# A change to a kernel

A Trainium2 kernel in raw Bass. Each change is traced through the code before it is run; then its result is given, and at the end why.

## The inputs

From the reference program:

~~~python
D_MODEL = 1024
BATCH = 1
SEQ = 512
DEPTH = 1
MEM_LEN = 256
EPS = 1e-6
S5_WIDTH = 512
S5_GROUP = 16
S5_GROUPS = S5_WIDTH // S5_GROUP
S5_STATE = 64
SGU_WIDTH = 1024
SGU_HEADS = 8
SGU_HEAD_DIM = SGU_WIDTH // SGU_HEADS
CHUNK = 128
XATTN_HEADS = 4
XATTN_HEAD_DIM = D_MODEL // XATTN_HEADS
D_FF = ((8 * D_MODEL // 3 + 255) // 256) * 256
OFF_U = S5_WIDTH
OFF_V = OFF_U + SGU_WIDTH
OFF_GA = OFF_V + SGU_WIDTH
OFF_GB = OFF_GA + D_MODEL
IN_COLS = OFF_GB + D_MODEL
DEPTH_2 = 2
HEAD_DIM = 64
BLOCK = 128
ROPE_THETA = 10000.0
FOX_HEADS = 8
DSA_HEADS = 8
IDX_HEADS = 4
IDX_DIM = 64
DSA_TOPK_MAX = 256
RET_HEADS = 8
SWA_Q_HEADS = 8
SWA_KV_HEADS = 2
SWA_WINDOW = 128
N_BRANCH = 4
BRANCH_WIDTH = 8 * HEAD_DIM
D_FF_2 = 2816
CONV_WIDTH = 3
N_IN = sum(COL_SIZES)
_drawn_inputs = setup_inputs
def setup_inputs(seed=0):
    out = dict(first_inputs(seed))
    for name, value in second_inputs(seed + 1).items():
        if name != "x":
            out[name + "_2"] = value
    return out
def setup_inputs(seed=0):
    import zlib
    import numpy as np
    out = dict(_drawn_inputs(seed))
    spreads = {}
    factors = {'s5_lam_re': 64.0,
     'sgu_ln_g': 6.073,
     'sgu_ln_b': 6.312,
     'sgu_bias': 3.577,
     'xattn_norm_g': 8.0,
     'mem_norm_g': 6.455,
     'forget_bias_2': 31.544,
     'ret_norm_2': 5.306,
     'attn_sinks_2': 59.47,
     'conv_b_2': 4.88,
     'final_norm_2': 7.737,
     'ffn_norm_g': 6.608,
     'ffn_norm_2': 3.678}
    for name, (base, spread) in spreads.items():
        noise = np.random.default_rng([zlib.crc32(name.encode()), seed]).standard_normal(out[name].shape)
        drawn = base * np.exp(spread * noise) if base else spread * noise
        out[name] = __import__('jax').numpy.asarray(drawn.astype(out[name].dtype))
    for name, factor in factors.items():
        out[name] = (out[name] * factor).astype(out[name].dtype)
    return out
~~~

## The kernel

This version passes the check below. Parts that the changes do not touch are left out, as marked.

~~~python
from contextlib import ExitStack
import numpy as np
import concourse.bass as bass
from concourse import mybir
ALU = mybir.AluOpType
ACT = mybir.ActivationFunctionType
F32 = mybir.dt.float32
F32R = mybir.dt.float32r
AXX = mybir.AxisListType.X
P = 128
T = 512
NB = T // P
# ... lines 13 to 40 left out
SPLITS = 4
# ... lines 42 to 50 left out
         [(f"{s}{n}b", u, 1) for n in range(4) for s, u in (("gt", 8), ("br", 4))],
         [("wo0", 8, 1), ("wo1", 8, 1)],
         [(f"up{g}", 8, 2) for g in range(NG)] + [("dn0", 22, 1), ("dn1", 22, 1)]]
def pad_units(parts):
    n = sum((p[1] if p[0] == "loop" else 1) * sum(u for _, u, dmas in (p[2] if p[0] == "loop" else p) if dmas)
            for p in parts)
    return parts + [[(None, -n % SLOTS, 0)]]
PRIMED = 1
PRODUCTS = ("P1", "P5", "P6", "P2", "P7", "P3", "P4")
QUADS = ("A11", "A21", "A22", "A12")
QUAD_READ = {"A11": 5, "A21": 5, "A22": 7, "A12": 6}
QUAD_SEEN = {"A11": 1, "A21": 2, "A22": 2, "A12": 4}
class Ring:
    def __init__(self):
        self.slot, self.split, self.before, self.landed, self.units = {}, {}, {}, {}, {}
        self.room, self.split_room = {}, {}
        self.quad_landed, self.quad_room, self.product_room = {}, {}, {}
        at = before = 0
        pieces, owner, split_owner = [0] * SLOTS, [0] * SLOTS, [0] * SPLITS
        seen, quad_owner, spare_owner = [0] * SLOTS, [0] * 4, 0
        stages = [("a", 0, pad_units(FIRST))] + [("b", l, pad_units(LAYER)) for l in range(LAYERS)]
        for stage, l, parts in stages:
            for part in parts:
                reps, body = (part[1], part[2]) if part[0] == "loop" else (1, part)
                for i in range(reps):
                    for name, units, dmas in body:
                        if name and not dmas:
                            key, n = (stage + name, l), int(name[2:]) - 2
                            self.units[stage + name] = units
                            for c, quad in enumerate(QUADS):
                                s = c + 4 * (n % 2)
                                pieces[s] += 64
                                self.quad_landed[key + (quad,)] = pieces[s]
                                space = max(owner[2 * c], owner[2 * c + 1]) if n % 2 else quad_owner[c]
                                self.quad_room[key + (quad,)] = max(space, seen[s])
                                seen[s] = before + QUAD_SEEN[quad]
                                if n % 2:
                                    owner[2 * c] = owner[2 * c + 1] = before + QUAD_READ[quad]
                                else:
                                    quad_owner[c] = before + QUAD_READ[quad]
                            for j in range(units):
                                buffer = (units * n + j + 2) % 3
                                room = max(split_owner[2 * buffer:2 * buffer + 2]) if buffer < 2 else spare_owner
                                self.before[(stage + name, j, l, i)] = before
                                self.product_room[key + (j,)] = room
                                before += 1
                                if buffer < 2:
                                    split_owner[2 * buffer] = split_owner[2 * buffer + 1] = before
                                else:
                                    spare_owner = before
                            continue
                        for u in range(units):
                            s, p = at % SLOTS, at % SPLITS
                            at += 1
                            if name is None:
                                continue
                            key = (stage + name, u)
                            pieces[s] += 16 * dmas
                            assert self.slot.setdefault(key, s) == s
                            self.split[key] = p
                            self.units[stage + name] = units
                            self.before[key + (l, i)] = before
                            self.landed[key + (l, i)] = pieces[s]
                            self.room[key] = max(self.room.get(key, -SLOTS), max(owner[s], seen[s]) - before)
                            self.split_room[key] = max(self.split_room.get(key, -SLOTS), split_owner[p] - before)
                            before += 1
# ... lines 117 to 123 stand in the diff
            ("out", 3, 40), ("turn_y", 3, 42), ("end", 0, 48)]
S5_UNITS = [(name, u) for name in ("azv0", "azv1", "azu0", "azu1", "aga0", "agb0") for u in range(8)]
TAPS_ASKED = {16: 0, 24: 1, 33: 2, 41: 3}
JOBS_FIRST = ["gain=0", "x0=1", "x1=0", "xa=1", "s5col=0", "s5C=0", "hx0=0",
              "zv0=0", "zv1=0", "zu0=0", "zu1=0", "ga0=0", "gb0=0"] + \
             [f"{task}{q}=1" for task, q, _ in S5_STEPS[:-1]] + \
             ["wsT=1", "glu=0", "ga1=1", "sv0=0", "sv1=1", "pa0=0", "pa1=1", "memT=0", "pb0=1",
              "gb1=0", "ss_mem=1", "pb1=1",
              "wo0=0", "wo1=1", "wk0=0", "ss_xa=1", "wk1=1", "wv0=0", "wv1=1", "wq0=0", "wq1=1",
              "xs0=0", "xs1=0", "xt0=0", "xt1=0", "xv0=0", "xv1=0", "xs2=0", "xs3=0", "xt2=0", "xt3=0", "xv2=0", "xv3=0",
              "xo0=1", "xo1=0", "up0=1", "ss_ff=0"] + [f"up{g}={1 - g % 2}" for g in range(1, NG)] + ["dn0=0", "vecs=1", "dn1=1"]
JOBS_LAYER = ["mix1=0", "ss_at=1", "mix2=1", "qB=0", "ix1=1", "ix2=1", "ix3=1", "lf=1", "qA=1", "kA=0", "vA=1",
              "ft=0", "qC=0", "kC=0", "vC=0", "qD=0", "gC=0", "gt0a=0", "tC=0", "gt1a=0", "gt2a=0",
              "br0a=0", "br1a=1", "br2a=0", "gt3a=1", "br3a=0"] + \
             [f"{s}{n}b" for n in range(4) for s in ("gt", "br")] + ["wo0=1", "wo1=0", "up0=1", "ss_ff=0"] + [f"up{g}={1 - g % 2}" for g in range(1, NG)]
JOBS_DOWN = [["dn0=0", "vecs=1", "dn1=1"], ["dn0=0", "out0=0", "dn1=1", "ss_fin=0"]]
PAIRS = 4
ATTEND = [(br, i, b) for br in ("fox", "dsa") for i in range(PAIRS) for b in (3, 1, 2, 0)]
SLIDE = [("swa", i, b) for i in range(PAIRS) for b in (3, 1, 2, 0)]
STEPS = ATTEND + SLIDE
AHEAD = 3
TILE_AT = {3: 0, 1: 1024, 2: 1536, 0: 2304}
def keys_of(s):
    br, _, b = STEPS[s]
    if br != "swa":
        return 0, (b + 1) * P
    return (0, P) if b == 0 else ((b - 1) * P, 2 * P)
def turns_of(s):
    return 1 if keys_of(s)[1] <= 2 * P else 2
def turns_before(s):
    return sum(turns_of(x) for x in range(s))
TURNS = turns_before(len(STEPS))
OUTS = {"fox": 0, "dsa": PAIRS, "ret": 2 * PAIRS, "swa": 3 * PAIRS}
ALL_OUTS = 4 * PAIRS
class Weave:
    def __init__(self, names, first, steps, taken):
        self.units = [(name, u) for name, n in names for u in range(n)]
        self.first, self.its = first, list(range(-AHEAD, steps + 1))
        self.taken = {it: taken(it) for it in self.its}
        assert sum(self.taken.values()) == len(self.units)
        self.steps = steps
    def begun(self, it):
        return sum(self.taken[x] for x in self.its if x < it)
    def at(self, it):
        return self.units[self.begun(it):self.begun(it) + self.taken[it]]
    def has(self, it):
        return 0 <= it < self.steps
WEAVE_A = Weave([("bqC", 8), ("bkC", 8), ("bvC", 8), ("bqD", 8), ("bgC", 8)], 0, len(ATTEND),
                lambda it: 2 if it <= 2 else 1 if it < len(ATTEND) - 1 else 0)
WEAVE_S = Weave([("bgt0a", 8), ("bgt1a", 8), ("bgt2a", 8), ("bbr0a", 4)], len(ATTEND), len(SLIDE),
                lambda it: 0 if it == 2 else 1 if it in (-1, 1) or 7 <= it < 15 else 2)
TURN_C = 1
STACK_A = {9: ("dsa", 0), 11: ("dsa", 1), 17: ("dsa", 2), 21: ("dsa", 3)}
STACK_S = {-2: ("swa", 1), 6: ("swa", 3)}
BY_BANK_A = ["azv1", "azu0", "azu1", "aga0", "agb0", "aglu"]
BY_BANK_B = ["bkC", "bvC", "bqD", "bgC", "bret", "btC", "bgt1a", "bgt2a", "bbr0a"]
class Jobs:
    def __init__(self):
        self.half, self.before = {}, {}
        last, count = 1, [0, 0]
        for stage, l, jobs in [("a", 0, JOBS_FIRST)] + [("b", l, JOBS_LAYER + JOBS_DOWN[l]) for l in range(LAYERS)]:
            for job in jobs:
                reps, body = job if isinstance(job, tuple) else (1, [job])
                for i in range(reps):
                    for name in body:
                        name, _, forced = name.partition("=")
# ... lines 190 to 207 left out
FIRST_PRODUCTS = 2
# ... lines 209 to 211 left out
def nth_products(stage, g, l=0):
    return g - FIRST_PRODUCTS
# ... lines 214 to 250 left out
def two_blocks(nc, I, out):
    ring, jobs = Ring(), Jobs()
    ds = bass.ds
    with ExitStack() as ctx:
# ... lines 255 to 272 left out
        wH = ctx.enter_context(nc.sbuf_tensor("wH", [P, SPLITS, 512], F32R))
        wL = ctx.enter_context(nc.sbuf_tensor("wL", [P, SPLITS, 512], F32R))
# ... lines 275 to 366 left out
        tokens_of.update({name: (token_high[n], token_rest[n]) for n, name in enumerate(("P5", "P6", "P7", "P4"))})
        kept = A(18432, 4, T)
        KEPT = ("P1", "P5", "U2", "U3")
        weight_sums = {"S1": A(26624, 4, half_t), "S2": A(11264, 4, half_t), "S4": A(26624, 4, half_t)}
        BANK = {"P1": 0, "P5": 2, "P6": 0, "P2": 1, "P7": 0, "P3": 2, "P4": 0}
        def quad_at(g, quad):
            c, n = QUADS.index(quad), g - FIRST_PRODUCTS
            return slot[:, 2 * c:2 * c + 2, :].rearrange("p s (k c) -> p (s k) c", k=2) if n % 2 else A(22528 + 1024 * c, 4, half_t)
        def product_whole(g, what):
            if what == "P7":
                return quad_at(g, "A21")
            return weight_sums[{"P5": "S1", "P6": "S2", "P3": "S4"}[what]] if what in ("P5", "P6", "P3") else \
                quad_at(g, {"P1": "A11", "P2": "A12", "P4": "A22"}[what])
        def product_weights(g, what):
            n = (len(PRODUCTS) * (g - FIRST_PRODUCTS) + PRODUCTS.index(what) + 2) % 3
# ... lines 382 to 424 left out
        def done(eng, name, l=0, i=0):
            eng.wait_ge(weights_used, ring.at(ring.before, name, ring.units[name] - 1, l, i) + 1)
        def product_done(eng, name, what, l=0):
            eng.wait_ge(weights_used, ring.at(ring.before, name, PRODUCTS.index(what), l, 0) + 1)
        def product_split(eng, name, what, l=0):
            eng.wait_ge(weights_split, ring.at(ring.before, name, PRODUCTS.index(what), l, 0) + 1)
        def splits_until(eng, name, what, l=0):
            eng.wait_ge(weights_split, ring.at(ring.before, name, PRODUCTS.index(what), l, 0))
        def kept_until(eng, stage, g, what, l=0):
            eng.wait_ge(S["products_kept"], 4 * nth_products(stage, g, l) + KEPT.index(what) + 1)
        def summed_until(eng, stage, g, what, l=0):
            eng.wait_ge(S["weights_summed"], 4 * nth_products(stage, g, l) + int(what[1]))
        def bank_free(name, j, l=0):
            if j == 3:
                return drained[jobs.half[name]], jobs.nth(name, l)
            first = (3 * len(BY_BANK_A) + 3 * len(BY_BANK_B) * l + 3 * BY_BANK_B.index(name)) if name in BY_BANK_B else \
                3 * BY_BANK_A.index(name)
            return S["bank_read"], first + j + 1
        def pair_banks(h):
            return banks(0)[:, h % 2 * 2:h % 2 * 2 + 2, :]
        def plain(eng):
            eng.nop(nofuse=True)
        def read_out(eng, name, l=0, i=0):
            eng.wait_ge(drained[jobs.half[name]], jobs.nth(name, l, i) + 1)
        def lin(w, r0, c0):
            return lambda u: [(slice(0, 512), w[ds(r0 + u * P, P), ds(c0, 512)])]
        block = ctx.enter_context(nc.Block())
        @block.sync
        def _(sp):
            rows = I["x"].rearrange("(b p) d -> p b d", p=P)
            sp.dma_start(vrow[V_MIX:V_MIX + KD, 0, :], I["mix_norm_g"].rearrange("(r p) -> r p", p=P)).then_inc(S["mix_gain_loaded"], 16)
            for b in range(NB):
                sp.dma_start(x_in[:, b, :], rows[:, b, :]).then_inc(S[f"x_loaded{b}"], 16)
            def load(name, pieces, l=0, i=0, units=None):
                for u in units or range(ring.units[name]):
                    s = ring.slot[(name, u)]
                    free = ring.at(ring.before, name, u, l, i) + ring.room[(name, u)]
                    if free > 0:
                        sp.wait_ge(weights_split, free)
                    for cols, src in pieces(u):
                        sp.dma_start(slot[:, s, cols], src).then_inc(landed[s], 16)
            w = I["w_in"]
            load("axa", lin(w, 0, 0), units=range(2))
            for n, key in ((4, "s5_lam_re"), (5, "s5_lam_im")):
                src = I[key].rearrange("(e g a) (b p) -> g e (a b) p", e=8, g=2, a=2, b=2)
                for g in range(2):
                    sp.dma_start(row[32 * g:32 * g + 32, n, :], src[g]).then_inc(S["s5_loaded"], 16)
            src = I["s5_log_step"].rearrange("(e g a) b -> g e (a b)", e=8, g=2, a=2)
            for g in range(2):
                sp.dma_start(row[32 * g:32 * g + 32, 6, 0:1], src[g].unsqueeze(2)).then_inc(S["s5_loaded"], 16)
            load("axa", lin(w, 0, 0), units=range(2, KD))
            b_rows = [I[key].rearrange("(e g j p) c -> g j p e c", e=8, g=2, j=4) for key in ("s5_b_re", "s5_b_im")]
            for n in range(2):
                to = bnat[n].rearrange("p (e j) c -> p e j c", j=4)
                for g in range(2):
                    for j in range(4):
                        sp.dma_start(to[STATE * g:STATE * g + STATE, :, j, :], b_rows[n][g][j]).then_inc(S["s5_b_loaded"], 16)
            woven_cols = {"azv0": 1536, "azv1": 2048, "azu0": 512, "azu1": 1024, "aga0": 2560, "agb0": 3584}
            def spread_taps(q):
                sp.wait_ge(S["s5_taps_ready"], q + 1)
                sp.dma_start(taps_kept[q], tap_rows).then_inc(S["s5_taps_kept"], 16)
                sp.wait_ge(S["s5_taps_kept"], 16 * q + 16)
                if q >= 2:
                    sp.wait_ge(S["s5_out"], q - 1)
                rows = taps_kept[q].rearrange("(x c) w -> c x w", c=CHAN)
                for s in range(CHUNK):
# ... lines 491 to 497 stand in the diff
                if n in TAPS_ASKED:
                    spread_taps(TAPS_ASKED[n])
                load(name, lin(w, 0, woven_cols[name]), units=[u])
            load("aglu", lin(I["s5_w_glu"], 0, 0))
            load("aga1", lin(w, 0, 3072))
            load("apa0", lin(I["w_proj_a"], 0, 0))
            load("apa1", lin(I["w_proj_a"], 0, 512))
            sp.wait_ge(S["sv_done"], 2)
            sp.dma_start(hT[:, :, :], x_kept).then_inc(S["moved"], 16)
            load("apb0", lin(I["w_proj_b"], 0, 0))
            load("agb1", lin(w, 0, 4096))
            load("apb1", lin(I["w_proj_b"], 0, 512))
            for name, key in (("wo", "w_out"), ("wk", "w_k"), ("wv", "w_v"), ("wq", "w_q"), ("xo", "w_xo")):
                for g in range(2):
                    load(f"a{name}{g}", lin(I[key], 0, 512 * g))
            def up(first, second, r0, g):
                return lambda u: [(slice(0, 256), first[ds(r0 + u * P, P), ds(g * 256, 256)]),
                                  (slice(256, 512), second(u, g))]
            def up_a(g):
                return up(I["w_gate"], lambda u, g: I["w_up"][ds(u * P, P), ds(g * 256, 256)], 0, g)
            for g in range(FIRST_PRODUCTS):
                load(f"aup{g}", up_a(g))
            def load_quad(name, quad, src, r0, c0, l=0):
                g = int(name[3:])
                free = ring.quad_room[(name, l, quad)]
                if free > 0:
                    sp.wait_ge(weights_split, free)
                for k in range(4):
                    sp.dma_start(quad_at(g, quad)[:, k, :], src[ds(r0 + k * P, P), ds(c0, half_t)])\
                      .then_inc(landed[QUADS.index(quad) + 4 * ((g - FIRST_PRODUCTS) % 2)], 16)
            done(sp, "axo1")
            for g in range(FIRST_PRODUCTS, NG):
                load_quad(f"aup{g}", "A11", I["w_gate"], 0, g * 256)
                load_quad(f"aup{g}", "A21", I["w_up"], 0, g * 256)
                load_quad(f"aup{g}", "A22", I["w_up"], T, g * 256)
                load_quad(f"aup{g}", "A12", I["w_gate"], T, g * 256)
            def layer_vecs(l):
                if l:
                    sp.wait_ge(S["merged_b"], PRIMED + l * 6)
                seen = S["layer_vecs_loaded"]
                for at, n, key in ((W_AT, 8, "attn_norm_2"), (W_FF, 8, "ffn_norm_2"), (W_RET, 4, "ret_norm_2"), (W_CB, 44, "conv_b_2")):
                    sp.dma_start(vrow[at:at + n, 0, :], I[key][ds(l, 1), :].rearrange("o (r p) -> (o r) p", p=P)).then_inc(seen, 16)
                of_conv = I["conv_w_2"]
                sp.dma_start(vrow[W_C2:W_C2 + 44, 0, :], of_conv[ds(l * 3 + 2, 1), :].rearrange("o (r p) -> (o r) p", p=P)).then_inc(seen, 16)
                sp.dma_start(vrow[0:88, 1, :], of_conv[ds(l * 3, 2), :].rearrange("o (r p) -> (o r) p", p=P)).then_inc(seen, 16)
                sp.dma_start(sink[:, :], I["attn_sinks_2"][ds(l, 1), :].to_broadcast([P, H])).then_inc(seen, 16)
                sp.dma_start(fbias[0:H, :], I["forget_bias_2"][ds(l, 1), :].rearrange("o h -> h o")).then_inc(seen, 16)
            sp.wait_ge(S["s5_turned"], 1)
            layer_vecs(0)
            for g in range(2):
                load(f"adn{g}", lin(I["w_down"], 0, 512 * g))
            w = I["w_in_2"]
            for l in range(LAYERS):
                r = l * D
                def cols(*pieces):
                    def unit(u):
                        at, got = 0, []
                        for c0, n in pieces:
                            got.append((slice(at, at + n), w[ds(r + u * P, P), c0:c0 + n]))
                            at += n
                        return got
                    return unit
                load("bmix1", cols((IDX_Q, 256), (DSA_K, 64), (IDX_K, 64), (SWA_K, 128)), l)
                load("bmix2", cols((FOX_F, 8), (IDX_W, 4), (DSA_V, 64), (SWA_V, 128)), l)
                def partners(name, buf, n):
                    read_out(sp, name, l)
# ... lines 564 to 624 left out
        def _(pe):
# ... lines 626 to 739 left out
            def turn_u(q):
# ... lines 741 to 746 left out
            def turn_v(q):
# ... lines 748 to 766 left out
            def drive(q):
# ... lines 768 to 800 left out
            for task, q, units in S5_STEPS:
                for name, u in S5_UNITS[done_units:units]:
                    if name == "azv0" and u == 0:
                        fill(name)
                    unit(ps[0], name, u, stream, tokens=NB if name[:3] == "azv" else None,
                         into=None if name == "azv0" else lambda j: bank_free(name, j))
                done_units = units
                if task == "plain":
                    turn_plain(q)
                elif task == "turn_u":
                    turn_u(q)
                elif task == "turn_v":
                    turn_v(q)
                elif task == "taps":
                    taps_of(q)
                elif task == "drive":
                    drive(q)
# ... lines 818 to 937 left out
            def seven_products(name, norm, l=0):
# ... lines 939 to 945 left out
                product(name, "P6", o, l)
                product(name, "P2", o, l, fresh=True)
                tokens_summed(norm, 2, l)
                kept_until(pe, stage, g, "U2", l)
# ... lines 950 to 955 left out
            for g in range(FIRST_PRODUCTS, NG):
# ... lines 957 to 1191 left out
        def _(act):
# ... lines 1193 to 1196 left out
            def round_units(name, l, i, units, cols):
                for u in units:
                    s, p = ring.slot[(name, u)], ring.split[(name, u)]
                    act.wait_ge(landed[s], ring.at(ring.landed, name, u, l, i))
                    free = ring.at(ring.before, name, u, l, i) + ring.split_room[(name, u)]
                    if free > 0:
                        act.wait_ge(weights_used, free)
                    act.activation(wH[:, p, 0:cols], slot[:, s, 0:cols], ACT.Copy).then_inc(weights_high, 1)
            def ahead(name, l=0, i=0, cols=512):
                round_units(name, l, i, range(SPLITS), cols)
            def others(name, l=0, i=0, cols=512):
                round_units(name, l, i, range(SPLITS, ring.units[name]), cols)
# ... lines 1209 to 1242 left out
                        round_units(second, l, 0, [4 + (k - 3) // 2], cols)
                round_units(second, l, 0, [7], cols)
            R = [row[0:64, n, :] for n in range(20)]
            def block_squares(b):
                act.wait_ge(S[f"x_loaded{b}"], 16)
                act.activation(x_squares[:, b, :], x_in[:, b, :], ACT.Square, accum_out=token_rms[:, b:b + 1]).then_inc(S["first_squared"], 1)
            def block_root(b):
                act.wait_ge(S["first_squared"], b + 1)
                act.activation(token_rms[:, b:b + 1], token_rms[:, b:b + 1], ACT.Sqrt, bias=eps, scale=1.0 / D).then_inc(S["token_root"], 1)
            act.wait_ge(S["constants_set"], 4)
            act.activation(spare_root, eps, ACT.Sqrt)
            block_squares(0)
            block_squares(1)
            block_root(0)
            block_root(1)
            block_squares(2)
            block_root(2)
            block_squares(3)
            block_root(3)
            round_units("axa", 0, 0, [0, 1], 512)
            read_out(act, "again")
            def first_high(k):
                act.wait_ge(S["x_turned"], k + 1)
                act.activation(nH[:, k, :], banks(jobs.half[f"ax{k // 4}"])[:, k % 4, :], ACT.Copy,
                               scale=vec0[:, V_MIX + k:V_MIX + k + 1]).then_inc(S["early_high"], 1)
            for k in range(4):
                first_high(k)
            act.wait_ge(S["s5_loaded"], 96)
            act.activation(row[0:64, 7, 0:1], row[0:64, 6, 0:1], ACT.Exp).then_inc(S["s5_circle"], 1)
            round_units("axa", 0, 0, [2], 512)
            first_high(4)
            act.wait_ge(S["s5_rows"], 1)
            act.activation(R[0], R[10], ACT.Exp).then_inc(S["s5_circle"], 1)
            round_units("axa", 0, 0, [3], 512)
            for k in range(5, KD):
                first_high(k)
            act.wait_ge(S["s5_rows"], 2)
            link(act.activation(R[11], R[1], ACT.Abs))
            act.activation(R[12], R[1], ACT.Sin, scale=TWO_PI).then_inc(S["s5_circle"], 1)
            act.activation(R[13], R[11], ACT.Sin, bias=half_pi[0:64, :], scale=-TWO_PI).then_inc(S["s5_circle"], 1)
            round_units("axa", 0, 0, [4, 5], 512)
            act.wait_ge(S["s5_turned"], 1)
            h = jobs.half["as5col"]
            for d in range(2):
                act.activation(s5col[:, 0:2, :].rearrange("p n (q d j) -> p n q d j", q=4, d=2)[:, :, :, d, :],
                               ps[h][:, 0:64].rearrange("p (n d q j) -> p n d q j", n=2, d=2, q=4)[:, :, d, :, :], ACT.Copy)
            act.activation(s5col[:, 2:4, :], ps[h][:, 64:128].rearrange("p (n x) -> p n x", n=2), ACT.Copy).then_inc(S["s5_col"], 1)
            evac(vec0[:, V_MEM:], ps[h][:, T + V_MEM:T + V_ROWS], h)
            act.wait_ge(S["s5_col"], 1)
            link(act.activation(s5col[:, 5, :], s5col[:, 0, :], ACT.Exp, scale=8.0))
            act.wait_ge(S["s5_lam_args"], 1)
            link(act.activation(lam_size, lam_size, ACT.Exp))
            act.wait_ge(S["s5_lam_args"], 2)
            act.activation(lam_whole, lam[0], ACT.Identity, bias=rounder).then_inc(S["s5_lam_parts"], 1)
            round_units("axa", 0, 0, [6, 7], 512)
            act.wait_ge(S["s5_turned"], 2)
            h = jobs.half["as5C"]
            for n in range(2):
                for d in range(2):
                    ins = act.activation(c_col[n].rearrange("p (q d j) c -> p q d (j c)", q=4, d=2)[:, :, d, :],
                                         ps[h][:, n * T + d * 256:n * T + d * 256 + 256].rearrange("p (q x) -> p q x", q=4), ACT.Copy)
            ins.then_inc(drained[h], 1)
            act.wait_ge(S["s5_lam_args"], 3)
            link(act.activation(lam_whole, lam[1], ACT.Abs))
            link(act.activation(lam[1], lam[1], ACT.Sin, scale=-TWO_PI))
            act.activation(lam[0], lam_whole, ACT.Sin, bias=half_pi, scale=-TWO_PI).then_inc(S["s5_lam_parts"], 1)
            def plain_x(g):
# ... lines 1310 to 1317 stand in the diff
            def circle(q):
                act.wait_ge(S["s5_angles"], 2 * q + 2)
                link(act.activation(decays_k, rot_sin, ACT.Abs))
# ... lines 1321 to 1328 stand in the diff
            def turned_y(q):
                act.wait_ge(S["s5_y_turned"], q + 1)
                evac(y[:, q, :].rearrange("p (k s) -> p s k", s=8), ps[1][:, 0:T].rearrange("p (s k) -> p s k", s=8), 1)
            def linear_read(name):
                done(act, name)
                h = jobs.half[name]
                if name == "azv0":
                    act.wait_ge(S["moved"], 16)
                if name[:3] == "azv":
                    at = 512 * int(name[3])
                    evac_by_bank(zv[:, :, at:at + 512], h, ACT.Gelu_apprx_tanh)
                elif name[:3] == "azu":
                    at = 4 * int(name[3])
                    evac_by_bank(zu[:, at:at + 4, :], h, ACT.Gelu_apprx_tanh)
                else:
                    evac_by_bank(gates_a[name[1:]], h, ACT.Sigmoid)
            ahead_units = S5_UNITS + [("aglu", u) for u in range(4)]
            rounded = SPLITS
            for task, q, units in S5_STEPS:
                for (name, u), (used, of_it) in zip(ahead_units[rounded:units + SPLITS], S5_UNITS[rounded - SPLITS:units]):
                    if of_it == KD - 1:
                        linear_read(used)
                    round_units(name, 0, 0, [u], 512)
                rounded = units + SPLITS
                if task == "plain":
                    plain_x(q)
                elif task == "turn_u":
                    act.wait_ge(S["s5_u_turned"], 1)
                    evac(ush, ps[1][:, :].rearrange("p (g k) -> p g k", k=CHUNKS), 1)
                elif task == "turn_v":
                    act.wait_ge(S["s5_v_turned"], q + 1)
                    evac(VT, ps[1][:, :].rearrange("p (n e s) -> p n e s", n=2, e=8), 1)
                elif task == "taps" and q:
                    circle(q)
                elif task == "out":
                    act.wait_ge(S["s5_out"], q + 1)
                    evac(yk.rearrange("p s (j c) -> p j s c", j=4), ps[1][:, 0:T].rearrange("p (j s c) -> p j s c", j=4, s=8), 1,
                         ACT.Gelu_apprx_tanh)
                    if q < QUARTERS - 1:
                        angles_whole(q + 1)
                    if q == 2:
                        act.dma_start(wsn, I["sgu_w"].rearrange("h t s -> t h s")).then_inc(S["sgu_w_loaded"], 16)
                    elif q == 3:
                        act.dma_start(lng, I["sgu_ln_g"].unsqueeze(0).to_broadcast([P, D])).then_inc(S["sgu_loaded"], 16)
                        act.dma_start(lnb, I["sgu_ln_b"].unsqueeze(0).to_broadcast([P, D])).then_inc(S["sgu_loaded"], 16)
                        act.dma_start(sgub, I["sgu_bias"].unsqueeze(0).to_broadcast([P, H, P])).then_inc(S["sgu_loaded"], 16)
                elif task == "turn_y":
                    turned_y(q)
                    if q == 2:
                        read_out(act, "aturn_y2")
                        act.activation(yH[:, 0:3, :], y[:, 0:3, :], ACT.Copy).then_inc(S["ya_high"], 1)
                    elif q == 3:
                        read_out(act, "aturn_y3")
                        act.activation(yH[:, 3, :], y[:, 3, :], ACT.Copy).then_inc(S["ya_high"], 1)
                if task == "drive" and q == 3:
                    act.wait_ge(S["zv_moments"], 1)
                    act.activation(stat[:, 56:60], stat[:, 48:56].rearrange("p (a b) -> p a b", b=2)[:, :, 1], ACT.Sqrt, bias=eps)\
                       .then_inc(S["zv_moments"], 1)
            act.wait_ge(S["ws_turned"], 1)
            h = jobs.half["awsT"]
            evac(wsT, ps[h][:, 0:H * P].rearrange("p (a b) -> p a b", b=P), h)
            ahead("aga1")
            done(act, "aglu")
            evac(sg_y, banks(jobs.half["aglu"]), jobs.half["aglu"], ACT.Sigmoid)
            act.wait_ge(S["ya_ready"], 1)
            act.activation(yH, y, ACT.Copy).then_inc(S["ya_high"], 1)
            others("aga1")
# ... lines 1396 to 1435 left out
            round_units("awk1", 0, 0, range(2, SPLITS), 512)
# ... lines 1437 to 1487 left out
            x_outs(0)
            x_outs(1)
            act.wait_ge(S["bank_done"], 1)
            act.activation(xq[:, 4:6, :], banks(1)[:, 0:2, :], ACT.Copy).then_inc(S["xq_read"], 1)
            done(act, "awq1")
            evac(xq[:, 6:8, :], banks(1)[:, 2:4, :], 1)
            round_units("axo0", 0, 0, [3], 512)
            x_exp(2)
            x_exp(3)
            round_units("axo0", 0, 0, [4, 5, 6], 512)
            x_turned(2)
            x_turned(3)
            round_units("axo0", 0, 0, [7], 512)
            x_outs(2)
            x_outs(3)
            ahead("axo1")
            gains = vec0[:, V_FF:V_FF + KD]
            half_state("ass_ff", gains)
            others("axo1")
            ahead("aup0")
            rest_state("ass_ff", gains)
            others("aup0")
            root("ass_ff")
            act.wait_ge(S["gains_joined"], 1)
            link(act.activation(gain_eps, gain_eps, ACT.Sqrt, bias=eps))
            second_linear("ass_ff", "aup0", "aup1")
            def round_ff(raw, g):
                act.activation(ffH[:, ds(g * 2, 2), :], raw, ACT.Copy).then_inc(S["ff_high"], 1)
            def token_sum_high(norm, n, l=0):
                act.wait_ge(S["normed_chunk"], split_chunks(norm, l) + KD + n + 1)
                act.activation(token_high[n], token_sums[n], ACT.Copy).then_inc(S["normed_high"], 1)
            def product_high(name, what, l=0):
                g = int(name[3:])
                free = ring.product_room[(name, l, PRODUCTS.index(what))]
                if free > 0:
                    act.wait_ge(weights_used, free)
                act.activation(product_weights(g, what)[0], product_whole(g, what), ACT.Copy).then_inc(weights_high, 1)
            def quad_seen(name, quad, l=0):
                n = int(name[3:]) - FIRST_PRODUCTS
                act.wait_ge(landed[QUADS.index(quad) + 4 * (n % 2)], ring.quad_landed[(name, l, quad)])
            def keep(name, what, product, l=0):
                product_done(act, name, product, l)
                o, at = ps[jobs.half[name]], BANK[product] * T
                act.activation(kept[:, KEPT.index(what), :], o[:, at:at + T], ACT.Copy).then_inc(S["products_kept"], 1)
            def whole_high(g):
                act.wait_ge(S["ff_multiplied"], g + 1)
                act.activation(ff_high[:, 2 * g:2 * g + 2, :], ff_raw[:, 2 * g:2 * g + 2, :], ACT.Copy).then_inc(S["ff_high"], 1)
            quad_seen("aup2", "A11")
            product_high("aup2", "P1")
            token_sum_high("ass_ff", 0)
            summed_until(act, "a", 2, "S1")
            product_high("aup2", "P5")
            token_sum_high("ass_ff", 1)
            token_sum_high("ass_ff", 2)
            for g in range(FIRST_PRODUCTS, NG):
                name, following = f"aup{g}", f"aup{g + 1}"
                summed_until(act, "a", g, "S2")
                product_high(name, "P6")
                quad_seen(name, "A12")
                product_high(name, "P2")
                keep(name, "P1", "P1")
                if g == FIRST_PRODUCTS:
                    act.wait_ge(S["up_scaled"], 1)
                    act.activation(ff_raw[:, 0:2, :], ff_raw[:, 0:2, :], ACT.Silu).then_inc(S["silu"], 1)
                    act.activation(ff_raw[:, 2:4, :], banks(jobs.half["aup1"], n=2), ACT.Silu).then_inc(S["silu"], 1)
                summed_until(act, "a", g, "S3")
                product_high(name, "P7")
# ... lines 1555 to 1563 stand in the diff
                    product_split(act, name, "P6")
                    whole_high(0)
                    whole_high(1)
                if g + 1 < NG:
                    quad_seen(following, "A11")
                    product_high(following, "P1")
                if g > FIRST_PRODUCTS:
                    act.wait_ge(S["ff_multiplied"], g)
                keep(name, "U3", "P7")
                if g + 1 < NG:
                    summed_until(act, "a", g + 1, "S1")
                    product_high(following, "P5")
                else:
                    whole_high(2)
                    whole_high(3)
                    round_units("adn0", 0, 0, [0, 1], 512)
                act.wait_ge(S["up_scaled"], 1 + nth_products("a", g) + 1)
                act.activation(ff_raw[:, 2 * g:2 * g + 2, :], ff_raw[:, 2 * g:2 * g + 2, :], ACT.Silu).then_inc(S["silu"], 1)
            whole_high(4)
            round_units("adn0", 0, 0, [2, 3], 512)
            done(act, f"aup{NG - 1}")
            whole_high(5)
            round_units("adn0", 0, 0, [4], 512)
            whole_high(6)
            act.wait_ge(S["ff_multiplied"], NG)
            for g in range(7, NG - 1):
                round_units("adn0", 0, 0, [g - 2], 512)
                whole_high(g)
            round_units("adn0", 0, 0, [NG - 3], 512)
            whole_high(NG - 1)
            def layer_vecs_read(l):
                act.wait_ge(S["vecs_turned"], l + 2)
                if l:
                    act.wait_ge(S["ff_split"], NG + l * NG)
                h = jobs.half["avecs" if l == 0 else "bvecs"]
                evac(vec[:, :], ps[h][:, 0:W_ROWS1 + W_ROWS2], h)
            round_units("adn0", 0, 0, range(NG - 2, 14), 512)
            layer_vecs_read(0)
            round_units("adn0", 0, 0, range(14, NF), 512)
            ahead("adn1")
            act.wait_ge(S["residual"], state_parts("bss_at") + 1)
            act.activation(gained[:, 0:4, :], hT[:, 0:4, :], ACT.Square).then_inc(S["squared"], 1)
            act.wait_ge(S["gains_joined"], 2)
            def gained_square(k):
                act.activation(gained[:, gained_at[1][k], :], hT[:, k, :], ACT.Square, scale=gain_eps[:, k:k + 1])\
                   .then_inc(S["gained_squared"], 1)
            for k in range(4):
                gained_square(k)
                early_high("bss_at", both, k)
            others("adn1")
            act.wait_ge(S["tables_loaded"], 16)
            for l in range(LAYERS):
                ahead("bmix1", l)
                if l == 0:
                    act.wait_ge(S["gained_squares"], 2)
                    act.wait_ge(S["summed_squares"], state_parts("bss_at") + 2)
                    for k in range(4, KD):
                        act.wait_ge(S["residual"], state_parts("bss_at") + k - 2)
                        act.activation(gained[:, gained_at[0][k], :], hT[:, k, :], ACT.Square).then_inc(S["squared"], 1)
                        gained_square(k)
                        early_high("bss_at", both, k)
                    others("bmix1", l)
                    act.wait_ge(S["summed"], nth_norm("bss_at"))
                    h = jobs.half["bss_at"]
                    act.activation(rms[:, :], ps[h][:, T:2 * T], ACT.Sqrt, bias=eps_square, scale=1.0 / D).then_inc(S["token_root"], 1)
                    evac(rms_first, ps[h][:, 0:T], h, ACT.Sqrt, bias=eps, scale=1.0 / D)
                else:
# ... lines 1631 to 1868 left out
                def conv_last(g):
# ... lines 1870 to 1873 left out
                    else:
                        act.wait_ge(S["up_scaled"], NG - FIRST_PRODUCTS + l + 2)
# ... lines 1876 to 1881 left out
                for g in range(NG):
# ... lines 1883 to 1892 left out
                    elif g == NG - 1:
                        round_units("bdn0", l, 0, range(SPLITS, 7), 512)
# ... lines 1895 to 1914 left out
            round_units("bdn1", 1, 0, range(SPLITS, 19), 512)
# ... lines 1916 to 1928 left out
        def _(dve):
# ... lines 1930 to 2227 left out
            read_out(dve, "azv0")
# ... lines 2229 to 2362 left out
            def quad_seen(name, quad, l=0):
                n = int(name[3:]) - FIRST_PRODUCTS
# ... lines 2365 to 2367 left out
            def sum_s1(name, l=0):
# ... lines 2369 to 2371 left out
                if g > FIRST_PRODUCTS:
                    product_split(dve, name[:3] + str(g - 1), "P3", l)
                weight_sum("S1", weight_sums["S1"], quad_at(g, "A21"), quad_at(g, "A22"), ALU.add)
            def sum_s2(name, l=0):
# ... lines 2376 to 2378 left out
                if g > FIRST_PRODUCTS:
                    product_split(dve, name[:3] + str(g - 1), "P6", l)
# ... lines 2381 to 2390 left out
            def product_rest(name, what, l=0):
                g = int(name[3:])
                dve.wait_ge(weights_high, ring.at(ring.before, name, PRODUCTS.index(what), l, 0) + 1)
                if g == FIRST_PRODUCTS and what == "P1":
# ... lines 2395 to 2410 left out
            def gate_second(name, l=0):
                g, o = int(name[3:]), ps[jobs.half[name]]
                product_done(dve, name, "P3", l)
                kept_until(dve, name[0], g, "U2", l)
# ... lines 2415 to 2437 left out
            for g in range(FIRST_PRODUCTS, NG):
                name, following = f"aup{g}", f"aup{g + 1}"
                if g > FIRST_PRODUCTS:
                    gated(f"aup{g - 1}")
                    product_rest(name, "P6")
                else:
                    product_rest(name, "P6")
# ... lines 2445 to 2447 left out
                if g > FIRST_PRODUCTS:
# ... lines 2449 to 2455 left out
                if g == FIRST_PRODUCTS:
# ... lines 2457 to 2492 left out
            for l in range(LAYERS):
# ... lines 2494 to 2532 left out
                def take_best(first, rounds):
                    plain(dve)
                    with dve.Fori(0, rounds) as r:
                        before = l * (6 * TOPK // 8) + first * 6 + r * 6
                        best = [None] + [stat[:, 112 + 8 * (b - 1):120 + 8 * (b - 1)] for b in range(1, NB)]
                        for b in range(1, NB):
                            dve.wait_ge(S["topk_step"], before + b)
                            plain(dve)
                            dve.max(best[b], score[b]).then_inc(S["topk_step"], 1)
                        for b in range(1, NB):
                            dve.wait_ge(S["topk_step"], before + 3 + b)
                            plain(dve)
# ... lines 2545 to 2740 left out
                def scaled_up_b():
# ... lines 2742 to 2744 left out
                    dve.wait_ge(S["up_scaled"], NG - FIRST_PRODUCTS + l + 2)
# ... lines 2746 to 2794 left out
        def _(pool):
# ... lines 2796 to 2817 left out
            rests("azv0", units=range(3))
# ... lines 2819 to 2825 left out
            rests("azv0", units=range(3, KD))
# ... lines 2827 to 2892 left out
~~~

## The check

Each version is built for the chip and then run in the instruction-level simulator with its race detector on. The run must end, and the outputs must be finite and agree with the reference within bounds. A version can fail by a data race, a semaphore race, a deadlock, NaN or inf, wrong values, a read of memory that it has not written, or a refusal by the build. The simulator fills memory that was never written with NaN and refuses most reads of bytes that still belong to an earlier tile.

## Change 1, to the kernel above

~~~diff
--- before.py
+++ after.py
@@ -117,7 +117,7 @@
                             owner[s] = split_owner[p] = seen[s] = before
     def at(self, table, name, u, l, i):
         return table[(name, u, l, i)]
-S5_STEPS = [("plain", 1, 1), ("turn_u", 0, 2), ("turn_v", 0, 3), ("taps", 0, 6), ("drive", 0, 8), ("turn_v", 1, 10),
+S5_STEPS = [("plain", 1, 3), ("turn_u", 0, 4), ("turn_v", 0, 5), ("taps", 0, 6), ("drive", 0, 8), ("turn_v", 1, 10),
             ("out", 0, 13), ("taps", 1, 14), ("turn_y", 0, 16), ("drive", 1, 17), ("turn_v", 2, 19),
             ("out", 1, 22), ("taps", 2, 23), ("turn_y", 1, 24), ("drive", 2, 25), ("turn_v", 3, 27),
             ("out", 2, 30), ("taps", 3, 31), ("turn_y", 2, 32), ("drive", 3, 33),
@@ -491,7 +491,7 @@
                     sp.dma_start(taps_in[q % 2][CHAN * s:CHAN * s + CHAN, :, :],
                                  rows[:, :, (7 - s) * CHAN:(15 - s) * CHAN]).then_inc(S["s5_taps_spread"], 16)
             for n, (name, u) in enumerate(S5_UNITS):
-                if n == 6:
+                if n == 7:
                     read_out(sp, "ahx0")
                     read_out(sp, "aplain1")
                     sp.dma_start(x_kept, hT[:, :, :]).then_inc(S["moved"], 16)
@@ -1310,8 +1310,9 @@
                 act.wait_ge(S["plain_turned"], g + 1)
                 h = jobs.half["aplain1" if g else "ahx0"]
                 evac(hT[:, 4 * g:4 * g + 4, :], banks(h), h)
+            round_units("azv0", 0, 0, [0], 512)
             plain_x(0)
-            round_units("azv0", 0, 0, [0], 512)
+            round_units("azv0", 0, 0, [1], 512)
             def angles_whole(q):
                 act.wait_ge(S["s5_angles"], 2 * q + 1)
                 act.activation(decays_k, rot_cos, ACT.Identity, bias=rounder).then_inc(S["s5_circle"], 1)
@@ -1321,8 +1322,9 @@
                 link(act.activation(rot_sin, rot_sin, ACT.Sin, scale=-TWO_PI))
                 act.activation(rot_cos, decays_k, ACT.Sin, bias=half_pi, scale=-TWO_PI).then_inc(S["s5_circle"], 1)
             angles_whole(0)
+            round_units("azv0", 0, 0, [2], 512)
             circle(0)
-            round_units("azv0", 0, 0, range(1, SPLITS), 512)
+            round_units("azv0", 0, 0, [3], 512)
             act.wait_ge(S["s5_bbar"], 4)
             done(act, "axa")
             evac(uk.rearrange("p g (a c) -> p a g c", a=4), ps[1][:, :].rearrange("p (a g c) -> p a g c", a=4, g=GROUPS), 1)
@@ -1555,9 +1557,11 @@
                 keep(name, "P5", "P5")
                 if g == FIRST_PRODUCTS:
                     token_sum_high("ass_ff", 3)
+                    keep(name, "U2", "P6")
                 summed_until(act, "a", g, "S4")
                 product_high(name, "P3")
-                keep(name, "U2", "P6")
+                if g > FIRST_PRODUCTS:
+                    keep(name, "U2", "P6")
                 quad_seen(name, "A22")
                 product_high(name, "P4")
                 if g == NG - 1:
~~~

### Trace

1. The hunks, in order.
 - `S5_STEPS`: plain 1 moves from 1 to 3 units, `turn_u` 0 from 2 to 4, and `turn_v` 0 from 3 to 5. PE and ACT both walk this list.
 - sync: the copy `x_kept <- hT` moves from before load n=6 to before n=7.
 - ACT prelude, two hunks: `azv0` rounding 0 moves ahead of `plain_x(0)`, 1 behind it, 2 between `angles_whole(0)` and `circle(0)`, and 3 after. Touches `slot`, `wH` and `weights_high`.
 - ACT at g=2: `keep(name, "U2", "P6")` moves ahead of the S4 wait and `product_high` of P3. Touches `kept[:, 2]`, bank 0 and `products_kept`.

2. Ring numbering. `Ring` does not read `S5_STEPS`, so slots, `before` and rooms are unchanged. PE still issues azv0 0, 1, 2, ... and ACT still rounds 0, 1, 2, ..., so the meaning of each `weights_high` value stays.

3. ACT loop by hand, with rounded=4. Plain 1 zips `ahead_units[4:7]` with `S5_UNITS[0:3]` and rounds azv0 units 4, 5, 6, then runs `plain_x(1)`. `turn_u` rounds unit 7, and `turn_v` rounds azv1 unit 0. Taps, units=6, rounds azv1 unit 1, and from there all is as before. The last step reaches 48+4=52, which is the length of `ahead_units` (48+4).

4. Can PE and ACT lock at plain 1? Rounding 4, 5, 6 needs the split buffers of units 0, 1, 2 to be used. PE consumes exactly units 0 to 2 before `turn_plain(1)`. Unit 0 has `into=None` and a `fill`; its highs 0 to 3 come from the prelude. At `turn_u`, unit 7 needs unit 3 used, and PE consumes unit 3 before turning u. At `turn_v`, azv1 unit 0 needs unit 4 used, and PE reaches it first. These waits have an order.

5. Can sync lock? Its copy waits on `read_out(sp, "aplain1")`, signalled after ACT rounds unit 6. With the old `n == 6` sync would hold unit 6 back and form a cycle. With `n == 7`, loads 0 to 6 are issued first. Unit 7 is rounded only in the `turn_u` step, after `plain_x(1)`, which frees sync. The edit closes that cycle.

6. Does the later copy race with writes over `hT`? `linear_read` of azv0 has `act.wait_ge(S["moved"], 16)`, and it comes when `of_it == 7`, well after. The reload of `hT` waits for `sv_done`.

7. Prelude rounding. Unit 0 needs axa unit 4 used, unit 1 axa 5, unit 2 axa 6, unit 3 axa 7. All axa highs, 6 and 7 included, are rounded before the `plain_x` definition. Does axa use depend on `plain_x(0)`? That evacuates the `hx0` half 0, while `xa=1` accumulates on half 1, so no printed drain couples them. A dependence of the axa rests on `circle(0)` would lie in left-out lines.

8. Pool issues `rests("azv0", units=range(3))`, then left-out lines, then `range(3, KD)`. PE now needs units 3 and 4 before `turn_v(0)`, where 0 to 2 used to suffice. Do the left-out pool lines wait for turned u or v? If so, unit 3's rest would never come and PE would stop. Those lines are not printed, so this stays a risk and is not a shown cycle.

9. PSUM. azv0 goes to `ps[0]`; plain 1, u and v use `ps[1]`, whose task order is kept. More azv0 matmuls therefore go ahead without touching half 1's banks.

10. Keep U2 at g=2. Semaphore order is P1, P5, U2, U3 before and after, so `kept_until` still counts 3 for U2. `keep` waits for P6 used, and P6's high was issued earlier on ACT. PE issues P2 to bank 1 next and holds for `kept_until(pe, stage, g, "U2", l)` before reusing bank 0 for P7, so the read of bank 0 is ordered.

11. Does P3 lose its room? Its buffer is (5+2)%3=1, last used by P6 at (2+2)%3=1. Having waited for P6 already, ACT passes at once. S4 needs DVE; the printed DVE waits on `kept_until` U2 come in `gate_second`, and an earlier keep only helps them. First-trip bytes of `kept[:, 2]` at 18432+1024 lose the S4 wait in front; their earlier owner is left out, while neighbouring rows P1 and P5 were already written earlier.

12. Forecast. No printed line gives a certain fault. The riskiest new order is azv0 units 3 and 4 ahead of `turn_v(0)` against pool's pause after unit 2; a hang there is the main alternative. The riskiest printed wait, sync against unit 6, is closed by `if n == 7:`. A pass is somewhat more likely than not.

Verdict before the run: it passes the check (chance of passing: 62 in 100).

### Result

The version passed the check. It also gave the right result on a Trainium2 chip.

## Why change 1 passed

A near version deadlocked:

~~~text
DeadlockException: Deadlock detected!
simulate(): machine quiescent with 62 timeline(s) still parked — deadlock:
  core 0 I-101: parked on SemWait { wait: SyncWait { sync_type: semaphore, id: 112, ant_name: Some("half1_drained"), wait_mode: sem_ge_imm, wait_value: Some(3), wait_reg: None }, receive_overhead_ns: 0 }
  core 0 I-19358: parked on SemWait { wait: SyncWait { sync_type: semaphore, id: 106, ant_name: Some("weights_landed6"), wait_mode: sem_ge_imm, wait_value: Some(32), wait_reg: None }, receive_overhead_ns: 4 }
[cut]
~~~

From that version to this one:

~~~diff
--- before.py
+++ after.py
@@ -492,5 +492,5 @@
                                  rows[:, :, (7 - s) * CHAN:(15 - s) * CHAN]).then_inc(S["s5_taps_spread"], 16)
             for n, (name, u) in enumerate(S5_UNITS):
-                if n == 6:
+                if n == 7:
                     read_out(sp, "ahx0")
                     read_out(sp, "aplain1")
~~~

The tightest place is the new `("plain", 1, 3)`. At that step ACT takes `ahead_units[4:7]`, so it rounds azv0 units 4, 5 and 6 before `plain_x(1)` drains half 1. Sync holds every load after its `read_out(sp, "aplain1")` until that drain. Unit 6 must therefore be asked for first, and `if n == 7:` does that: loads 0 to 6 precede the wait, and unit 7 is rounded only at `turn_u`, after `plain_x(1)`.

The near version keeps `n == 6`. Its message fits exactly. `half1_drained` at 3 is sync's wait: x0, xa and plain1 are the first three jobs of half 1. `weights_landed6` at 32 is the second 16 on slot 6: axa unit 6 gave the first, and azv0 unit 6, at position 14, gives the second. I-101 is likely sync and I-19358 likely ACT, each waiting for the other.

The rule comes from the code: a load that ACT needs before a drain must stand ahead of the wait for that drain on the loading queue. Before change 1 ACT rounded only unit 4 at that step, so `n == 6` was safe.

The trace in hindsight. The forecast was right. Step 5 decided it: it found the cycle that `n == 6` would form and the line that removes it, and the near run shows that cycle. Steps 3 and 4 supply its counts, which hold on recount: units 4 to 6 at plain 1, unit 7 at `turn_u`, 52 at the end. Steps 10 and 11 also hold: U2 is the third count, and P6 and P3 both use buffer 1.

Step 7's possible link to the axa rests, step 8's pool order and the earlier owner of `kept[:, 2]` in step 11 rested on left-out lines. The check and the chip run settle that none of them fails in this version.

To carry over. When a change makes one engine consume more loads before it signals a drain, count the last load it needs and check that the loading queue issues that load before its own wait for the drain.
